# A change to a kernel

A Trainium2 kernel in raw Bass. Each change is traced through the code before it is run; then its result is given, and at the end why.

## The inputs

From the reference program:

~~~python
D_MODEL = 1024
BATCH = 1
SEQ = 512
DEPTH = 2
DEC_BATCH = 8
DEC_SEQ = 1
PAST_LEN = 4096
PAGE_SIZE = 128
N_EVEN = (DEPTH + 1) // 2
N_ODD = DEPTH // 2
CHUNK = 64
CONV_W = 4
EPS = 1e-6
DN_HEADS = 4
DN_DK = 128
DN_DV = 128
DN_QK = DN_HEADS * DN_DK
DN_V = DN_HEADS * DN_DV
DN_CONV_DIM = 2 * DN_QK + DN_V
SSM_HEADS = 8
SSM_P = 64
SSM_INNER = SSM_HEADS * SSM_P
SSM_GROUPS = 2
SSM_N = 128
SSM_CONV_DIM = SSM_INNER + 2 * SSM_GROUPS * SSM_N
MIX_EVEN = DN_V + SSM_INNER
IN_EVEN = DN_CONV_DIM + 2 * DN_HEADS + DN_V + SSM_INNER + SSM_CONV_DIM + SSM_HEADS
GLA_HEADS = 4
GLA_DK = 128
GLA_DV = 256
GLA_K = GLA_HEADS * GLA_DK
GLA_V = GLA_HEADS * GLA_DV
GLA_LR = 16
GLA_NORMALIZER = 16.0
IN_ODD = 2 * GLA_K + 2 * GLA_V + GLA_LR
PEER_HEADS = 8
PEER_DQ = 256
PEER_NKEYS = 128
PEER_TOPK = 16
PEER_N = PEER_NKEYS * PEER_NKEYS
PEER_BLOCK = 256
kernel_name = "hybrid_gdn_ssd_gla_peer_step"
~~~

The reference program's inputs, by name, type and shape:

~~~text
x_prompt: float32 [1, 512, 1024]
x_sample: float32 [8, 1, 1024]
state_dn_conv: float32 [1, 8, 3, 1536]
state_dn: float32 [1, 8, 4, 128, 128]
state_ssm_conv: float32 [1, 8, 3, 1024]
state_ssm: float32 [1, 8, 8, 64, 128]
state_gla: float32 [1, 8, 4, 128, 256]
ln_mix: float32 [2, 1024]
ln_ffn: float32 [2, 1024]
ln_final: float32 [1024]
w_in_even: float32 [1, 1024, 3600]
w_out_even: float32 [1, 1024, 1024]
dn_conv_w: float32 [1, 4, 1536]
dn_a_log: float32 [1, 4]
dn_dt_bias: float32 [1, 4]
dn_norm_w: float32 [1, 128]
ssm_conv_w: float32 [1, 4, 1024]
ssm_conv_b: float32 [1, 1024]
ssm_a_log: float32 [1, 8]
ssm_dt_bias: float32 [1, 8]
ssm_d: float32 [1, 8]
ssm_norm_w: float32 [1, 512]
w_in_odd: float32 [1, 1024, 3088]
gla_w_gate2: float32 [1, 16, 512]
gla_b_gate: float32 [1, 512]
gla_norm_w: float32 [1, 256]
w_out_odd: float32 [1, 1024, 1024]
peer_w_q: float32 [2, 1024, 2048]
peer_keys1: float32 [2, 8, 128, 128]
peer_keys2: float32 [2, 8, 128, 128]
peer_u: float32 [2, 16384, 1024]
peer_v: float32 [2, 16384, 1024]
~~~

## The kernel

This version passes the check below. Parts that the changes do not touch are left out, as marked.

~~~python
import concourse.bass as bass
from concourse import mybir
from contextlib import ExitStack
P = 128
D = 1024
KD = D // P
NP_TOK = 512
NS_TOK = 8
T = 520
EPS = 1e-6
NKEY = 128
TOPK = 16
PH = 8
# ... lines 14 to 27 left out
GEMMS = [("even_in", 28), ("even_out", 8), ("query0", 16), ("odd_in", 24), ("odd_out", 8), ("query1", 16)]
BLOCKS = dict(GEMMS)
BASE = {name: sum(b for _, b in GEMMS[:k]) for k, (name, _) in enumerate(GEMMS)}
NBLOCKS = sum(BLOCKS.values())
S = 4
PAIR_AT = (0, 256)
PAIR_N = (256, 264)
MAXN = 264
TILE_AT = (0, 128, 256, 384, 512)
ROWS = (P, P, P, P, NS_TOK)
ORDER = [(name, p) for names in (("even_in", "even_out", "query0"), ("odd_in", "odd_out", "query1"))
         for p in range(2) for name in names]
FIRST_BLOCK = {k: sum(BLOCKS[n] for n, _ in ORDER[:i]) for i, k in enumerate(ORDER)}
# ... lines 41 to 49 left out
TURNED = [g - n for g, n in enumerate(SUMMED)]
# ... lines 51 to 54 left out
GROUP = 2
def score_no(u, h=PH - 1):
    return h + 1 if u == 0 else PH + u
END = 1 << 30
# ... lines 59 to 66 stand in the diff
    return min(ODD_B + off, FIRST[7] - 1) if p else min(ODD_A + off, FIRST[5] - 1)
def topk_slot(u, off):
    at, _, limit = TOPK_AT[u]
    return -1 if u == 0 else min(at + off, limit)
def step_off(u, i):
# ... lines 72 to 83 stand in the diff
        self.slot = next(work, END)
    def upto(self, now):
        while self.slot <= now:
            self.slot = next(self.work, END)
def build_program(nc, io):
# ... lines 89 to 92 left out
    with ExitStack() as ctx:
        def sb(name, shape, dt=f32):
            return ctx.enter_context(nc.sbuf_tensor(name, shape, dt))
        sems = {}
        def sem(name):
            if name not in sems:
                sems[name] = ctx.enter_context(nc.semaphore(name))
            return sems[name]
        xT = sb("xT", [P, KD, T])
        wring = sb("wring", [P, WSLOTS, KD, P])
        masks = sb("masks", [P, NMASK, P])
# ... lines 104 to 110 stand in the diff
        glr_w = sb("glr_w", [P, KD, 16])
        small_b = sb("small_b", [P, 16])
        a_log = sb("a_log", [P, 12])
        head_w = sb("head_w", [P, 16])
        gate2 = sb("gate2", [17, 512])
        pack = sb("pack", [P, 144])
        ps = ctx.enter_context(nc.psum_tensor("ps", [P, 8, 512], f32))
        ident = masks[:, IDENT, :]
        ones = masks[:, ONES, :]
# ... lines 120 to 136 left out
        hT = sb("hT", [P, KD, MAXN])
# ... lines 138 to 141 left out
        KEEP = 8912
        keep = sb("keep", [P, KEEP])
        SCRATCH = 11400
        scratch = sb("scratch", [P, SCRATCH])
        class Region:
            def __init__(self, of, size, at=0):
                self.of, self.at, self.end = of, at, size
            def take(self, *shape, dt=f32):
                n = 1
                for x in shape:
                    n *= x
                v = self.of[:, self.at:self.at + n]
                self.at += n
                assert self.at <= self.end, (self.at, self.end)
                if dt != f32:
                    v = v.bitcast(dt)
                if len(shape) == 2:
                    v = v.rearrange("p (a b) -> p a b", a=shape[0])
                if len(shape) == 3:
                    v = v.rearrange("p (a b c) -> p a b c", a=shape[0], b=shape[1])
                return v
        ev = Region(keep, KEEP)
        conv = ev.take(20, MAXN)
        gz = ev.take(8, MAXN)
        hist = ev.take(20, 3)
        tail_c = ev.take(3, 20)
        g_raw = ev.take(5, 16)
        g_abs = ev.take(5, 16)
        g_sp = ev.take(5, 16)
        g12 = ev.take(5, 12)
        beta = ev.take(5, 4)
        neg_a = ev.take(12)
        norm_at = ev.at
# ... lines 175 to 180 stand in the diff
        temps = (scan_temps(Region(scratch, SCRATCH)),
                 scan_temps(Region(ring[:, :, :].rearrange("p r d -> p (r d)"), RING * 2 * D)))
        SCAN_BANKS = ((0, 1, 2, 3, 7), (4, 5, 6, 7, 3), (2, 3, 4, 5, 6))
        cv = Region(scratch, SCRATCH)
        buf_c = cv.take(3, 20, NS_TOK)
# ... lines 186 to 191 stand in the diff
        sm_ssm = sm.take(NS_TOK, 512)
        sm_r = sm.take(4, NS_TOK)
# ... lines 194 to 197 left out
        od = Region(keep, KEEP)
        oproj = od.take(24, MAXN)
# ... lines 200 to 205 left out
        nrt = nm.take(MAXN)
        ok = Region(scratch, SCRATCH)
# ... lines 208 to 211 left out
        sm_a2 = ok.take(4, NS_TOK)
        sm_q = ok.take(4, NS_TOK)
# ... lines 214 to 220 stand in the diff
        keys = tk.take(2 * PH, NKEY)
        score = tk.take(2 * PH, NKEY)
        eq = score.rearrange("p a b -> p (a b)").rearrange("p (h c) -> p h c", h=PH)
        cand_at = tk.at
        cand = tk.take(PH, TOPK * TOPK)
        late = Region(scratch, tk.at, cand_at)
# ... lines 227 to 275 left out
        def side_by_side(scan):
            first, second = Strand(scan(0)), Strand(scan(1))
# ... lines 278 to 299 left out
                        sp.wait_ge(sem("gemm_done"), b - WSLOTS + 1)
# ... lines 301 to 303 left out
        def _(pool):
            LAG = RING
            def even(p):
                def at(off):
                    return even_slot(p, off + LAG)
                if p:
                    yield at(E_IN + done_off("even_in", 19))
                    pool.wait_ge(sem("chosen"), 2)
# ... lines 312 to 314 left out
                    pool.dma_start(io["o_conv_s"], new_c).then_inc(sem("conv_stored"), 16)
                    pool.dma_start(io["o_conv_p"], tail_c).then_inc(sem("conv_stored"), 16)
# ... lines 317 to 345 left out
            def odd(p):
                def at(off):
# ... lines 348 to 383 left out
            for u, (L, t) in enumerate(UNITS):
                if t == S:
                    pool.wait_ge(sem("tail_chosen"), L + 1)
                elif u:
                    pool.wait_ge(sem("chosen"), u + 1)
# ... lines 389 to 402 left out
            pool.wait_ge(sem("conv_stored"), 32)
# ... lines 404 to 409 left out
        def _(pe):
            def mm(out, lhsT, rhs, start=True, stop=True):
                return pe.matmul(out, lhsT, rhs, start=start, stop=stop)
            def norm(k, p):
# ... lines 414 to 416 left out
                mm(ps[:, 2, 0:n], ones, nacc[:, 0:n]).then_inc(sem("ssq_ready"), 1)
            def first_scores(h):
                pe.wait_ge(sem("keys_loaded"), 16)
                pe.wait_ge(sem("gemm_free"), FIRST_BLOCK["query0", 0] + 2 * h + 2)
                if h >= 4:
                    pe.wait_ge(sem("score_ready"), score_no(0, h - 4))
# ... lines 423 to 428 stand in the diff
                pe.wait_ge(sem("h_ready") if norm is not None else sem("mix_ready"),
                           norm_no(norm, p) + 1 if norm is not None else 2 * (name == "odd_out") + p + 1)
                for j in range(BLOCKS[name]):
                    b = FIRST_BLOCK[name, p] + j
                    for c in range(KD):
                        if (KD * j + c) % RATE[name] == 0:
                            yield slot(p, off + (KD * j + c) // RATE[name])
                        if c == 0:
                            pe.wait_ge(sem(f"w_loaded{b % WSLOTS}"), 16 * (b // WSLOTS + 1))
                            if b >= 2:
# ... lines 439 to 444 stand in the diff
                        if j == BLOCKS[name] - 1:
                            first_scores(j // 2)
            def scan_even(n):
                slot = even_scan(n)
                q, m = n % 2, n // 2
                A, B, C, E, G = SCAN_BANKS[min(n, 2)]
                (dec, erow, nmat, qkt, kbt, kout, vb, pmat, xmat, vt, qi, xd, xo, nl, btk, eend, gct, egc, b_e, d_end) = temps[n == 1]
                kb, wt, vn = vt, vt, xmat
                at = 128 * (n % 2)
                def col(b):
                    return conv[:, b, at:at + P]
                yield slot(0)
# ... lines 457 to 463 stand in the diff
                    mm(ps[:, A + h // 4, (h % 4) * P:(h % 4 + 1) * P], g12[:, n, h:h + 1].to_broadcast([P, P]), causal)
                yield slot(3)
                mm(ps[:, G, 0:12], causal, g12[:, n, :])
                yield slot(4)
                for h in range(4):
                    last = mm(ps[:, E, h * P:(h + 1) * P], beta[:, n, h:h + 1].to_broadcast([P, P]), ident)
# ... lines 470 to 558 left out
            def sample_even():
# ... lines 560 to 600 left out
                for k in range(4):
                    yield slot(29 + k // 2)
                    for b in range(NS_TOK):
                        last = mm(ps[:, 5, 32 + k * 8 + b:32 + k * 8 + b + 1], sm_ssm[:, b, k * P:(k + 1) * P],
                                  conv[:, 18 + k // 2, c0 + b:c0 + b + 1])
                last.then_inc(sem("sm_y_mm"), 1)
            def even(p):
                n = PAIR_N[p]
# ... lines 609 to 651 stand in the diff
            def scan_odd(n):
                slot = odd_scan(n)
                i, at = n % 2, 128 * (n % 2)
# ... lines 655 to 660 left out
                pe.wait_ge(sem("gemm_free"), FIRST_BLOCK["odd_in", n // 2] + BLOCKS["odd_in"])
# ... lines 662 to 724 left out
            def odd(p):
# ... lines 726 to 728 left out
                pe.wait_ge(sem("htok_ready"), (4, 6)[p])
# ... lines 730 to 744 left out
                    yield from scan_odd(2 * p + i)
                if p:
# ... lines 747 to 763 stand in the diff
                for p in range(3):
                    yield from norm(4, p)
            def choice():
                for u, (L, t) in enumerate(UNITS):
                    rows, p = ROWS[t], t >= 2
                    at = TILE_AT[t] - PAIR_AT[p]
# ... lines 770 to 772 left out
                    pe.wait_ge(sem("gemm_free"), FIRST_BLOCK[name, int(p)] + BLOCKS[name])
                    if u:
                        pe.wait_ge(sem("htok_ready"), max(HTOK[0:u]))
# ... lines 776 to 781 left out
                    if u:
# ... lines 783 to 789 left out
                        last.then_inc(sem("score_mm"), 1)
                    if t != S:
                        yield topk_slot(u, 5)
                        pe.wait_ge(sem("score_ready"), score_no(u))
# ... lines 794 to 800 left out
                    if t == S:
# ... lines 802 to 807 left out
                        pe.wait_ge(sem("chosen"), u + 1)
# ... lines 809 to 821 left out
            for u, (L, t) in enumerate(UNITS):
                if t == S:
                    pe.wait_ge(sem("tail_chosen"), L + 1)
                    pe.wait_ge(sem("htok_ready"), max(HTOK[0:u + 2]))
# ... lines 826 to 849 left out
                rows = ROWS[t]
# ... lines 851 to 856 left out
        def _(act):
            def f(out, in_, func, **k):
                return act.activation(out, in_, func, **k)
            def square(k, p, c):
# ... lines 861 to 864 left out
                elif k % 2:
                    act.wait_ge(sem("gemm_free"), FIRST_BLOCK[("even_out", "odd_out")[k // 2], p] + c + 1)
# ... lines 867 to 870 left out
                f(nsq[:, c % 2, 0:n], xT[:, c, c0:c0 + n], ACT.Square).then_inc(sem("squares_ready"), 1)
            def root(k, p):
                n = norm_cols(k, p)[1]
                act.wait_ge(sem("ssq_ready"), norm_no(k, p) + 1)
                f(nrt[:, 0:n], ps[:, 2, 0:n], ACT.Sqrt, scale=1.0 / D, bias=eps[:, 0:1]).then_inc(sem("root_ready"), 1)
# ... lines 876 to 882 left out
            def copy(name, p, j, dst):
                b = FIRST_BLOCK[name, p] + j
                act.wait_ge(sem("gemm_done"), b + 1)
                f(dst, ps[:, 2 + b % 2, 0:PAIR_N[p]], ACT.Copy).then_inc(sem("gemm_free"), 1)
            def first_scores(h):
                act.wait_ge(sem("score_mm"), score_no(0, h))
                f(score[:, 2 * h:2 * h + 2, :].rearrange("p k i -> p (k i)"),
                  ps[:, 4 + h % 4, 0:2 * P], ACT.Copy).then_inc(sem("score_ready"), 1)
            def query_copies(L, p, slot, off):
                for j in range(2 * PH):
                    yield slot(p, off + done_off(f"query{L}", j) + 1)
                    if p and j == 0:
                        for name, count in ((("even_stored", 64),), (("gla_chunk_stored0", 32), ("gla_chunk_stored1", 32)))[L]:
                            act.wait_ge(sem(name), count)
                    copy(f"query{L}", p, j, query[:, j, 0:PAIR_N[p]])
                    if L == 0 and p == 0 and j >= 4 and j % 2 == 0:
                        first_scores(j // 2 - 2)
# ... lines 900 to 908 stand in the diff
                A, B, C, E, G = SCAN_BANKS[min(n, 2)]
                (dec, erow, nmat, qkt, kbt, kout, vb, pmat, xmat, vt, qi, xd, xo, nl, btk, eend, gct, egc, b_e, d_end) = temps[n == 1]
                kb, wt, vn = vt, vt, xmat
                yield slot(5)
                act.wait_ge(sem(f"dec_ready{q}"), m + 1)
                f(dec, dec, ACT.Exp)
                f(egc, gct, ACT.Exp)
                f(erow, ps[:, A:A + 3, :].rearrange("p b (h i) -> p (b h) i", h=4), ACT.Exp).then_inc(sem(f"erow_ready{q}"), 1)
                for l in range(1, LEVELS):
                    yield slot(12 + 3 * (l - 1))
                    act.wait_ge(sem(f"vt_mm{q}"), 6 * m + l)
                    f(vt, bank4(A), ACT.Copy).then_inc(sem(f"vt_ready{q}"), 1)
                yield slot(29)
                act.wait_ge(sem(f"end_mm{q}"), 4 * m + 1)
                f(wt, bank4(E), ACT.Copy, scale=-1.0).then_inc(sem(f"end_copied{q}"), 1)
                yield slot(30)
                act.wait_ge(sem(f"end_mm{q}"), 4 * m + 2)
                f(vn, bank4(A), ACT.Copy).then_inc(sem(f"end_copied{q}"), 1)
            def even(p):
                n = PAIR_N[p]
                yield from norm(0, p)
                for j in range(28):
                    yield even_slot(p, E_IN + done_off("even_in", j) + 1)
                    if j < 20:
# ... lines 933 to 935 left out
                        act.wait_ge(sem("gemm_done"), b + 1)
# ... lines 937 to 941 left out
                        copy("even_in", p, j, stage[:, j % 2, 3:3 + n])
                    else:
                        copy("even_in", p, j, gz[:, j - 20, 0:n])
                    if j % 4 == 1 and 4 < j < 24:
                        i = j // 4 - 1
# ... lines 947 to 952 stand in the diff
                if p:
# ... lines 954 to 980 stand in the diff
                    for i in range(2):
                        yield from scan_even(2 * p + i)
                if p:
                    yield even_slot(1, E_SAMPLE)
                    act.wait_ge(sem("even_group"), 5)
                    f(sm_val[0:NS_TOK, 0:12], g12[0:NS_TOK, 4, :], ACT.Exp).then_inc(sem("sm_exp"), 1)
                yield even_slot(p, E_MIX)
                act.wait_ge(sem("mixed"), p + 1)
                f(sq8[:, 0:4, 0:n], hT[:, 0:4, 0:n], ACT.Square).then_inc(sem("sq_ready"), 1)
# ... lines 990 to 998 stand in the diff
                slot = odd_scan(n)
                yield slot(1)
                act.wait_ge(sem("dm_ready"), n + 1)
                f(e_q, dm, ACT.Exp)
                f(e_k, dm, ACT.Exp, scale=-1.0)
                f(e_b, bt, ACT.Exp)
                f(dl, dl, ACT.Exp).then_inc(sem("exps_ready"), 1)
# ... lines 1006 to 1008 left out
            def odd(p):
# ... lines 1010 to 1020 left out
                f(gk2, gk2, ACT.Exp, scale=-1.0).then_inc(sem("act_gk"), 1)
                if p:
                    f(sm_a2, sm_a2, ACT.Exp, scale=-1.0).then_inc(sem("act_gk"), 1)
                act.wait_ge(sem("act_gk"), (1, 4)[p])
                f(gk2, gk2, ACT.Ln, bias=eps[:, 2:3]).then_inc(sem("act_gk"), 1)
                if p:
                    f(sm_a2, sm_a2, ACT.Ln, bias=eps[:, 2:3]).then_inc(sem("act_gk"), 1)
                    yield odd_slot(p, O_GK + 5)
                    act.wait_ge(sem("sm_gk"), 1)
                    f(sm_a, sm_a, ACT.Exp, scale=1.0 / 16).then_inc(sem("sm_alpha"), 1)
                for i in range(2):
                    yield from scan_odd(2 * p + i)
                    if i == 0:
                        yield odd_scan(2 * p)(8)
                        act.wait_ge(sem("gemm_free"), FIRST_BLOCK["odd_in", p] + 24)
                        f(oproj[:, 16:24, 0:n], oproj[:, 16:24, 0:n], ACT.Silu).then_inc(sem("gz_ready"), 1)
                yield odd_slot(p, O_MIX[p])
                act.wait_ge(sem("mixed"), 3 + p)
                if p:
                    act.wait_ge(sem("gla_chunk_stored0"), 32)
# ... lines 1041 to 1047 stand in the diff
                act.wait_ge(sem("params"), 16 * NLOADS)
                act.wait_ge(sem("eps_ready"), 1)
# ... lines 1050 to 1054 left out
            def choice():
                for u, (L, t) in enumerate(UNITS):
                    rows = ROWS[t]
# ... lines 1058 to 1062 left out
                    if u:
                        act.wait_ge(sem("score_mm"), score_no(u))
                        act.wait_ge(sem("chosen"), u)
# ... lines 1066 to 1069 left out
                    if t != S:
# ... lines 1071 to 1079 left out
                        last.then_inc(sem("htok_ready"), 1)
# ... lines 1081 to 1083 left out
                    f(v, v, ACT.Exp).then_inc(sem("best_exp"), 1)
# ... lines 1085 to 1087 left out
            for u, (L, t) in enumerate(UNITS):
                for k in range(COUNT[u]):
# ... lines 1090 to 1095 left out
                    f(gated[:, s:s + 1], act_v[:, s:s + 1], ACT.Copy, scale=gate).then_inc(sem("gated"), 1)
                    if not ASIDE[g]:
# ... lines 1098 to 1105 left out
                        f(dst, src, ACT.Copy, scale=gated[:, s:s + 1]).then_inc(sem("weighed"), 1)
# ... lines 1107 to 1113 left out
                rows = ROWS[t]
                f(otok[0:rows].rearrange("p (b i) -> p b i", b=2), ps[0:rows, 0:2, :], ACT.Copy).then_inc(sem("otok_ready"), 1)
            front.upto(END - 1)
        @block.vector
        def _(dve):
            tt, stt, tsc, cp = dve.tensor_tensor, dve.scalar_tensor_tensor, dve.tensor_scalar, dve.tensor_copy
            SUB, ADD, MUL = ALU.subtract, ALU.add, ALU.mult
            scale = float(P) ** -0.5
# ... lines 1122 to 1158 left out
            def residual(name, p, k):
                c0, n = PAIR_AT[p], PAIR_N[p]
                slot = norm_slot(k, p)
                for j in range(KD):
                    yield slot(done_off(name, j) + 1)
                    b = FIRST_BLOCK[name, p] + j
                    dve.wait_ge(sem("gemm_done"), b + 1)
                    x = xT[:, j, c0:c0 + n]
                    tt(x, ps[:, 2 + b % 2, 0:n], x, ADD).then_inc(sem("gemm_free"), 1)
# ... lines 1168 to 1172 left out
            def conv_block(p, j):
                b = FIRST_BLOCK["even_in", p] + j
                dve.wait_ge(sem("gemm_free"), b + 1)
# ... lines 1176 to 1184 left out
            def conv_sample():
# ... lines 1186 to 1188 left out
                dve.wait_ge(sem("chosen"), 2)
                tt(acc_c, x_new, wcol(3), MUL)
                cp(tail_c.rearrange("p k n -> p n k"), ends[:, :, 0:3])
                for k in range(3):
                    tt(tmp_c, buf_c[:, k], wcol(k), MUL)
                    dve.drain()
                    tt(acc_c, acc_c, tmp_c, ADD)
                    cp(new_c[:, k], x_new if k == 2 else buf_c[:, k + 1])
# ... lines 1197 to 1218 stand in the diff
                    cp(g_raw[0:NS_TOK, 4, :], ps[0:NS_TOK, 4, 32:48])
                signal("gates_read")
                tt(g_raw[:, r], g_raw[:, r], small_b[:, :].rearrange("p (a c) -> p a c", a=1).to_broadcast([P, count, 16]), ADD)
                dve.drain()
                stt(g_abs[:, r], g_raw[:, r], -1.0, g_raw[:, r], MUL, ALU.max)
                tsc(g_sp[:, r], g_raw[:, r], 0.0, None, ALU.max)
                signal("gates_abs")
            def gates_even_end(p):
                count = 2 + p
                r = slice(2 * p, 2 * p + count)
                dve.wait_ge(sem("gates_act"), p + 1)
                tt(g_sp[:, r], g_sp[:, r], g_abs[:, r], ADD)
                if p == 0:
                    tsc(neg_a, neg_a, -1.0, None, MUL)
                dve.drain()
                tt(g12[:, r], g_sp[:, r, 0:12], neg_a.rearrange("p (a c) -> p a c", a=1).to_broadcast([P, count, 12]), MUL)
                signal("g_ready")
            def scan_even(n):
                slot = even_scan(n)
                q, m = n % 2, n // 2
                A, B, C, E, G = SCAN_BANKS[min(n, 2)]
# ... lines 1240 to 1242 left out
                at = 128 * (n % 2)
# ... lines 1244 to 1326 left out
            def sample_even():
# ... lines 1328 to 1388 left out
                cp(hT[:, 4:8, S_], ps[:, 5, 32:64].rearrange("p (h b) -> p h b", h=4))
            def mix_even(p):
                n = PAIR_N[p]
                signal("mixed")
                yield even_slot(p, E_MIX)
                dve.wait_ge(sem("gz_ready"), p + 1)
                for k in range(4):
# ... lines 1396 to 1415 stand in the diff
                if p == 0:
                    dve.drain()
                    dve.memset(stage[:, :, 0:3], 0.0)
                for j in range(20):
# ... lines 1420 to 1432 stand in the diff
                else:
                    dve.wait_ge(sem("conv_stored"), 32)
# ... lines 1435 to 1443 stand in the diff
            def gates_odd(p):
                yield odd_slot(p, O_GK + 3)
# ... lines 1446 to 1449 left out
                stt(gk2, gk, -2.0, g2, MUL, ADD)
# ... lines 1451 to 1473 left out
            def scan_odd(n):
                slot = odd_scan(n)
                at = 128 * (n % 2)
# ... lines 1477 to 1510 left out
            def sample_odd():
# ... lines 1512 to 1514 left out
                tsc(sm_q, oproj[:, 0:4, 256:264], scale, None, MUL).then_inc(sem("sm_q_ready"), 1)
                dve.wait_ge(sem("sm_alpha"), 1)
                for q in range(4):
# ... lines 1518 to 1526 left out
                    for b in range(2):
                        yield slot(5 + 9 * q + b)
                        dve.wait_ge(sem("gla_rows"), q + 1)
                        for h in range(4):
                            s = sm_gla[q % 2][:, b * 4 + h, :]
                            o = 256 + 2 * q + b
                            stt(s, ps[:, 2 + 2 * b + h // 2, (h % 2) * 256:(h % 2) * 256 + 256], oproj[:, 4 + h, o:o + 1], s, MUL, ADD)
                    signal("gla_states_new")
                yield slot(11 + 27)
                dve.wait_ge(sem("gla_o_mm"), 4)
                cp(hT[:, :, 256:264], ps[:, 6, 0:64].rearrange("p (k b) -> p k b", k=8))
# ... lines 1538 to 1551 stand in the diff
                signal("mix_ready")
            def odd(p):
# ... lines 1554 to 1563 left out
            def mixers():
                for c, v in enumerate((EPS, P * EPS, 1.0)):
                    dve.memset(eps[:, c:c + 1], v)
                dve.memset(g_raw, 0.0)
# ... lines 1568 to 1573 stand in the diff
                    for p in range(2):
                        yield from layer(p)
                for p in range(3):
                    yield from norm(4, p)
            def topk_step(u, i):
                L, t = UNITS[u]
                rows = ROWS[t]
                R = slice(0, rows)
                if i == 0:
                    dve.wait_ge(sem("score_ready"), score_no(u))
# ... lines 1584 to 1642 left out
                elif i == 137:
                    dve.sem_inc(sem("chosen"), 1)
# ... lines 1645 to 1655 left out
            def first_choice(h):
                dve.wait_ge(sem("score_ready"), score_no(0, h + GROUP - 1))
                halves, heads = range(2 * h, 2 * h + 2 * GROUP), range(h, h + GROUP)
# ... lines 1659 to 1698 left out
                stt(picked[:, 0, cols], ids[:, 0, cols], float(NKEY), ids[:, 1, cols], MUL, ADD).then_inc(sem("first_picked"), 1)
            def sample_choice(u, L):
# ... lines 1701 to 1703 left out
                dve.wait_ge(sem("score_ready"), score_no(u))
# ... lines 1705 to 1794 left out
            for u, (L, t) in enumerate(UNITS):
                if t != S:
                    dve.wait_ge(sem("htok_ready"), HTOK[u])
# ... lines 1798 to 1802 left out
                for k in range(COUNT[u]):
# ... lines 1804 to 1813 left out
                    stt(x, x, 1.0, h, MUL, MUL, accum_out=pre[:, g % SMALL:g % SMALL + 1]).then_inc(sem("dotted"), 1)
# ... lines 1815 to 1850 left out
def kernel(**inp):
# ... lines 1852 to 1854 left out
    A = {k: np.asarray(v) for k, v in inp.items()}
    f = np.ascontiguousarray
    def rows(w):
# ... lines 1858 to 1864 left out
    qk, v_in, glr, og = np.split(wo, [1024, 2048, 2064], axis=1)
# ... lines 1866 to 1870 left out
    ins = dict(
# ... lines 1872 to 1878 left out
        small_w=rows(np.concatenate([a_in, dt_in, b_in], axis=1)),
        glr_w=rows(glr),
        head_w=np.concatenate([cols(A["dn_norm_w"][0]), cols(A["ssm_norm_w"][0]),
# ... lines 1882 to 1885 left out
        a_log=np.concatenate([A["dn_a_log"][0], A["ssm_a_log"][0]])[None],
# ... lines 1887 to 1917 left out
~~~

## The check

Each version is built for the chip and then run in the instruction-level simulator with its race detector on. The run must end, and the outputs must be finite and agree with the reference within bounds. A version can fail by a data race, a semaphore race, a deadlock, NaN or inf, wrong values, a read of memory that it has not written, or a refusal by the build. The simulator fills memory that was never written with NaN and refuses most reads of bytes that still belong to an earlier tile.

## Change 1, to the kernel above

~~~diff
--- before.py
+++ after.py
@@ -59,8 +59,8 @@
 EVEN_B, ODD_A, ODD_B = 0, 260, 521
 RATE = {"even_in": 6, "even_out": 6, "query0": 6, "odd_in": 4, "odd_out": 4, "query1": 4}
 LEAD = 2
-TOPK_AT = [(-1, 1, -1), (0, 4, 127), (213, 5, 255), (256, 5, 383), (290, 6, 511),
-           (432, 2, 519), (521, 5, 647), (732, 5, 775), (777, 6, 903), (793, 3, 911)]
+TOPK_AT = [(-1, 1, -1), (0, 4, 127), (211, 5, 255), (256, 5, 383), (290, 6, 511),
+           (434, 2, 519), (521, 5, 647), (734, 5, 775), (777, 6, 903), (793, 3, 911)]
 def even_slot(p, off):
     return min(EVEN_B + off, FIRST[2] - 1) if p else -1
 def odd_slot(p, off):
@@ -72,12 +72,14 @@
     return 5 + i // TOPK_AT[u][1]
 def done_off(name, j):
     return (KD * j + KD - 1) // RATE[name]
-E_NORM, E_IN, E_GATE, E_L2, E_SCAN, E_SCAN_LEN = 0, 8, 46, 52, 56, 37
-E_SAMPLE, E_MIX, E_OUT, E_QUERY = 130, 166, 173, 190
+E_NORM, E_IN, E_SCAN, E_SCAN_LEN = 0, 8, 50, 37
+E_SAMPLE, E_MIX, E_OUT, E_QUERY = 124, 160, 171, 188
 SKEW = 8
 O_NORM, O_IN, O_GK, O_SCAN, O_SCAN_LEN = 0, 13, 62, 70, 18
 O_SAMPLE = 106
-O_MIX, O_OUT, O_QUERY = (107, 148), (115, 156), (137, 178)
+O_MIX, O_OUT, O_QUERY = (107, 148), (117, 158), (139, 180)
+L2, SAMPLE_L2, MIX, ODD_MIX = (1, 3), 4, (2, 5), (6, 7)
+SQ_L2, SQ_SAMPLE, SQ_MIX, SQ_ODD = (1, 4), 5, (3, 7), (8, 9)
 class Strand:
     def __init__(self, work):
         self.work = work
@@ -104,7 +106,7 @@
         ln = sb("ln", [P, 5, KD])
         iota = sb("iota", [P, TOPK])
         oneh = sb("oneh", [P, NS_TOK * NS_TOK])
-        eps = sb("eps", [P, 4])
+        eps = sb("eps", [P, 6])
         conv_w = sb("conv_w", [P, 20, 4])
         conv_b = sb("conv_b", [P, 20])
         small_w = sb("small_w", [P, KD, 16])
@@ -175,6 +177,8 @@
         stage = ev.take(2, MAXN + 3)
         ends = ev.take(20, 3 + NS_TOK)
         x_new = ends[:, :, 3:3 + NS_TOK]
+        root_rows = ev.take(MAXN)
+        sample_sq = stage[:, 0, 0:8 * NS_TOK].rearrange("p (h b) -> p h b", h=8)
         def scan_temps(sc):
             return [sc.take(12, P), sc.take(12, P)] + [sc.take(4, P) for _ in range(11)] + \
                 [sc.take(4, 512), sc.take(2, P), sc.take(12), sc.take(12), sc.take(12), sc.take(4), sc.take(8)]
@@ -186,6 +190,7 @@
         new_c = cv.take(3, 20, NS_TOK)
         acc_c = cv.take(20, NS_TOK)
         tmp_c = cv.take(20, NS_TOK)
+        sq_qk = Region(scratch, SCRATCH, cv.at).take(8, 256)
         sq8 = Region(scratch, SCRATCH, 9000).take(8, MAXN)
         sm = Region(scratch, 9000)
         sm_dn = sm.take(32, P)
@@ -214,7 +219,6 @@
         og = Region(scratch, SCRATCH)
         sm_gla = [og.take(8, 256) for _ in range(2)]
         o_sq = og.take(8, MAXN)
-        o_r = og.take(4, MAXN)
         assert og.at <= ok.at - 96
         tk = Region(scratch, SCRATCH)
         query = tk.take(2 * PH, MAXN)
@@ -423,6 +427,35 @@
                 for k in (2 * h, 2 * h + 1):
                     last = mm(ps[:, 4 + h % 4, (k % 2) * P:(k % 2 + 1) * P], query[:, k, 0:P], keys[:, k, :])
                 last.then_inc(sem("score_mm"), 1)
+            def head_sums(out, squares, heads, first=True, final=True):
+                for i, h in enumerate(heads):
+                    last = mm(out, oneh[:, NS_TOK * h:NS_TOK * h + NS_TOK], squares(i),
+                              first and i == 0, final and i == len(heads) - 1)
+                if final:
+                    last.then_inc(sem("sums_ready"), 1)
+            def head_rows(outs, n):
+                for h, out in enumerate(outs):
+                    last = mm(out, ident[0:NS_TOK, h:h + 1].to_broadcast([NS_TOK, P]), root_rows[0:NS_TOK, 0:n])
+                last.then_inc(sem("rows_ready"), 1)
+            def even_gates(p, i):
+                if p and i == 0:
+                    pe.wait_ge(sem("htok_ready"), 2)
+                rows = NS_TOK if i == 2 else P
+                for c in range(KD):
+                    last = mm(ps[0:rows, 4, 16 * i:16 * i + 16], hT[:, c, i * P:i * P + rows], small_w[:, c, :],
+                              c == 0, c == KD - 1)
+                if i == 1 + p:
+                    last.then_inc(sem("gates_mm"), 1)
+            def beside_even_in(p, j):
+                if j in range(3, 5 + p):
+                    even_gates(p, j - 3)
+                if j == 14:
+                    pe.wait_ge(sem("sq_ready"), SQ_L2[p])
+                    head_sums(ps[0:NS_TOK, 5, 0:256], lambda b: sq_qk[:, b, :], range(8))
+                if j == 18:
+                    pe.wait_ge(sem("gates_read"), p + 1)
+                    pe.wait_ge(sem("inverse"), L2[p])
+                    head_rows([ps[:, 4 + b // 2, (b % 2) * 256:(b % 2) * 256 + 256] for b in range(8)], 256)
             def gemm(name, p, slot, off, norm):
                 n = PAIR_N[p]
                 yield slot(p, off)
@@ -439,6 +472,8 @@
                                 pe.wait_ge(sem("gemm_free"), b - 1)
                         last = mm(ps[:, 2 + b % 2, 0:n], wring[:, b % WSLOTS, c, :], hT[:, c, 0:n], c == 0, c == KD - 1)
                     last.then_inc(sem("gemm_done"), 1)
+                    if name == "even_in":
+                        beside_even_in(p, j)
                     if (name, p) == ("query0", 0) and j % 2 == 1:
                         if j > 1:
                             first_scores(j // 2 - 1)
@@ -457,7 +492,8 @@
                 pe.wait_ge(sem("g_ready"), n // 2 + 1)
                 if n != 1:
                     pe.wait_ge(sem("even_group"), n + 1)
-                pe.wait_ge(sem("l2_done"), 2 * (n // 2) + 2)
+                pe.wait_ge(sem("l2_done"), n // 2 + 1)
+                pe.wait_ge(sem("conv_silu"), 5 + 6 * (n // 2))
                 for h in range(12):
                     if h % 4 == 0:
                         yield slot(h // 4)
@@ -609,43 +645,28 @@
                 yield from norm(0, p)
                 yield from gemm("even_in", p, even_slot, E_IN, 0)
                 if p:
-                    pe.wait_ge(sem("htok_ready"), 2)
-                tiles = (0, 1) if p == 0 else (0, 1, 2)
-                for i in tiles:
-                    rows = NS_TOK if i == 2 else P
-                    for c in range(KD):
-                        if c % 4 == 0:
-                            yield even_slot(p, E_GATE + 2 * i + c // 4)
-                        last = mm(ps[0:rows, 4, 16 * i:16 * i + 16], hT[:, c, i * P:i * P + rows], small_w[:, c, :],
-                                  c == 0, c == KD - 1)
-                last.then_inc(sem("gates_mm"), 1)
-                for r in range(2):
-                    yield even_slot(p, E_L2 + 2 * r)
-                    pe.wait_ge(sem("gates_read"), p + 1)
-                    pe.wait_ge(sem("sq_ready"), 4 * p + r + 1)
-                    if r:
-                        pe.wait_ge(sem("roots_ready"), 4 * p + r)
-                    for b in range(4):
-                        last = mm(ps[:, 4 + b, 0:n], ones, sq8[:, 4 * r + b, 0:n])
-                    last.then_inc(sem("sums_ready"), 1)
+                    yield even_slot(p, E_SCAN)
+                    pe.wait_ge(sem("sq_ready"), SQ_SAMPLE)
+                    head_sums(ps[0:NS_TOK, 7, 0:NS_TOK], lambda b: sample_sq[:, b, :], range(8))
                 if p == 0:
                     side_by_side(scan_even)
                 else:
-                    for i in range(2):
-                        yield from scan_even(2 * p + i)
-                if p:
+                    yield from scan_even(2)
+                    yield even_slot(p, E_SCAN + E_SCAN_LEN)
+                    pe.wait_ge(sem("inverse"), SAMPLE_L2)
+                    head_rows([ps[:, 7, 64 + NS_TOK * h:64 + NS_TOK * h + NS_TOK] for h in range(8)], NS_TOK)
+                    yield from scan_even(3)
                     yield from sample_even()
-                yield even_slot(p, E_MIX)
+                yield even_slot(p, E_MIX + 3)
                 pe.wait_ge(sem("mixed"), p + 1)
-                pe.wait_ge(sem("sq_ready"), 4 * p + 3)
-                for b in range(4):
-                    last = mm(ps[:, 4 + b, 0:n], ones, sq8[:, b, 0:n])
-                last.then_inc(sem("sums_ready"), 1)
-                yield even_slot(p, E_MIX + 1)
-                pe.wait_ge(sem("sq_ready"), 4 * p + 4)
-                for b in range(4):
-                    last = mm(ps[:, 2 + b // 2, 0:n], ones, sq8[:, 4 + b, 0:n], b % 2 == 0, b % 2 == 1)
-                last.then_inc(sem("sums_ready"), 1)
+                pe.wait_ge(sem("sq_ready"), SQ_MIX[p] - 1)
+                head_sums(ps[0:NS_TOK, 4, 0:n], lambda b: sq8[:, b, 0:n], range(4), final=False)
+                yield even_slot(p, E_MIX + 4)
+                pe.wait_ge(sem("sq_ready"), SQ_MIX[p])
+                head_sums(ps[0:NS_TOK, 4, 0:n], lambda b: sq8[:, 4 + b, 0:n], (4, 4, 5, 5), first=False)
+                yield even_slot(p, E_MIX + 8)
+                pe.wait_ge(sem("inverse"), MIX[p])
+                head_rows([ps[:, b, 0:n] for b in (4, 5, 6, 7, 2, 3)], n)
                 yield from gemm("even_out", p, even_slot, E_OUT, None)
                 yield from norm(1, p)
                 yield from gemm("query0", p, even_slot, E_QUERY, 1)
@@ -747,17 +768,17 @@
                     yield from sample_odd()
                 yield odd_slot(p, O_MIX[p])
                 pe.wait_ge(sem("mixed"), 3 + p)
-                pe.wait_ge(sem("sq_ready"), 9 + p)
-                for b in range(8):
-                    if b == 4:
-                        yield odd_slot(p, O_MIX[p] + 1)
-                    last = mm(ps[:, 4 + b // 2, 0:n], ones, o_sq[:, b, 0:n], b % 2 == 0, b % 2 == 1)
-                last.then_inc(sem("sums_ready"), 1)
+                pe.wait_ge(sem("sq_ready"), SQ_ODD[p])
+                head_sums(ps[0:NS_TOK, 4, 0:n], lambda b: o_sq[:, b, 0:n], (0, 0, 1, 1, 2, 2, 3, 3))
+                yield odd_slot(p, O_MIX[p] + 6)
+                pe.wait_ge(sem("inverse"), ODD_MIX[p])
+                head_rows([ps[:, 4 + h, 0:n] for h in range(4)], n)
                 yield from gemm("odd_out", p, odd_slot, O_OUT[p], None)
                 yield from norm(3, p)
                 yield from gemm("query1", p, odd_slot, O_QUERY[p], 3)
             def mixers():
                 pe.wait_ge(sem("params"), 16 * NLOADS)
+                pe.wait_ge(sem("eps_ready"), 1)
                 for layer in (even, odd):
                     for p in range(2):
                         yield from layer(p)
@@ -900,9 +921,19 @@
                 if L == 0 and p == 0:
                     first_scores(PH - 2)
                     first_scores(PH - 1)
-            def roots(count, out, in_, scale, e):
+            def roots(count, in_, scale, bias):
                 act.wait_ge(sem("sums_ready"), count)
-                f(out, in_, ACT.Sqrt, scale=scale, bias=eps[:, e:e + 1]).then_inc(sem("roots_ready"), 1)
+                f(root_rows[0:NS_TOK, 0:in_.shape[1]], in_, ACT.Sqrt, scale=scale, bias=bias).then_inc(sem("roots_ready"), 1)
+            R8 = slice(0, NS_TOK)
+            def gates_even(p):
+                r = slice(2 * p, 2 * p + 2 + p)
+                act.wait_ge(sem("gates_abs"), p + 1)
+                f(g_abs[:, r], g_abs[:, r], ACT.Exp, scale=-1.0).then_inc(sem("gates_exp"), 1)
+                if p == 0:
+                    f(neg_a, a_log[:, :], ACT.Exp)
+                act.wait_ge(sem("gates_exp"), p + 1)
+                f(g_abs[:, r], g_abs[:, r], ACT.Ln, bias=eps[:, 2:3])
+                f(beta[:, r], g_raw[:, r, 12:16], ACT.Sigmoid).then_inc(sem("gates_act"), 1)
             def scan_even(n):
                 slot = even_scan(n)
                 q, m = n % 2, n // 2
@@ -947,6 +978,15 @@
                         act.wait_ge(sem("conv_done"), 20 * p + 4 * i + 4)
                         x = conv[:, 4 * i:4 * i + 4, 0:256]
                         f(x, x, ACT.Silu).then_inc(sem("conv_silu"), 1)
+                    if j == 8:
+                        gates_even(p)
+                    if j == 10:
+                        act.wait_ge(sem("conv_silu"), 6 * p + 2)
+                        if p:
+                            act.wait_ge(sem("score_mm"), score_no(1))
+                        f(sq_qk, conv[:, 0:8, 0:256], ACT.Square).then_inc(sem("sq_ready"), 1)
+                    if j == 14:
+                        roots(L2[p], ps[R8, 5, 0:256], eps[R8, 3:4], eps[R8, 4:5])
                 yield even_slot(p, E_IN + done_off("even_in", 27) + 2)
                 act.wait_ge(sem("gemm_free"), FIRST_BLOCK["even_in", p] + 28)
                 f(gz[:, :, 0:n], gz[:, :, 0:n], ACT.Silu).then_inc(sem("gz_ready"), 1)
@@ -954,27 +994,11 @@
                     act.wait_ge(sem("conv_done"), 41)
                     x = conv[:, :, 256:264]
                     f(x, x, ACT.Silu).then_inc(sem("conv_silu"), 1)
-                yield even_slot(p, E_L2 - 1)
-                act.wait_ge(sem("conv_silu"), 5 + 6 * p)
                 if p:
-                    act.wait_ge(sem("chosen"), 2)
-                    act.wait_ge(sem("conv_stored"), 32)
-                f(sq8[:, 0:4, 0:n], conv[:, 0:4, 0:n], ACT.Square).then_inc(sem("sq_ready"), 1)
-                yield even_slot(p, E_L2)
-                f(sq8[:, 4:8, 0:n], conv[:, 4:8, 0:n], ACT.Square).then_inc(sem("sq_ready"), 1)
-                r = slice(2 * p, 2 * p + 2 + p)
-                yield even_slot(p, E_L2 + 1)
-                roots(4 * p + 1, sq8[:, 0:4, 0:n], ps[:, 4:8, 0:n], float(P), 1)
-                yield even_slot(p, E_L2 + 2)
-                act.wait_ge(sem("gates_abs"), p + 1)
-                f(g_abs[:, r], g_abs[:, r], ACT.Exp, scale=-1.0).then_inc(sem("gates_exp"), 1)
-                if p == 0:
-                    f(neg_a, a_log[:, :], ACT.Exp)
-                act.wait_ge(sem("gates_exp"), p + 1)
-                f(g_abs[:, r], g_abs[:, r], ACT.Ln, bias=eps[:, 2:3])
-                f(beta[:, r], g_raw[:, r, 12:16], ACT.Sigmoid).then_inc(sem("gates_act"), 1)
-                yield even_slot(p, E_L2 + 3)
-                roots(4 * p + 2, sq8[:, 4:8, 0:n], ps[:, 4:8, 0:n], 1.0, 0)
+                    act.wait_ge(sem("conv_silu"), 11)
+                    f(sample_sq, conv[:, 0:8, 256:264], ACT.Square).then_inc(sem("sq_ready"), 1)
+                    yield even_slot(p, E_SCAN + 2)
+                    roots(SAMPLE_L2, ps[R8, 7, 0:NS_TOK], eps[R8, 3:4], eps[R8, 4:5])
                 if p == 0:
                     side_by_side(scan_even)
                 else:
@@ -990,9 +1014,8 @@
                 yield even_slot(p, E_MIX + 1)
                 act.wait_ge(sem("ssm_gated"), p + 1)
                 f(sq8[:, 4:8, 0:n], hT[:, 4:8, 0:n], ACT.Square).then_inc(sem("sq_ready"), 1)
-                roots(4 * p + 3, sq8[:, 0:4, 0:n], ps[:, 4:8, 0:n], 1.0 / P, 0)
-                yield even_slot(p, E_MIX + 2)
-                roots(4 * p + 4, sq8[:, 4:6, 0:n], ps[:, 2:4, 0:n], 1.0 / 256, 0)
+                yield even_slot(p, E_MIX + 4)
+                roots(MIX[p], ps[R8, 4, 0:n], eps[R8, 5:6], eps[R8, 0:1])
                 yield from norm(1, p)
                 yield from query_copies(0, p, even_slot, E_QUERY)
             def scan_odd(n):
@@ -1041,7 +1064,7 @@
                     act.wait_ge(sem("gla_chunk_stored1"), 32)
                 f(o_sq[:, :, 0:n], hT[:, :, 0:n], ACT.Square).then_inc(sem("sq_ready"), 1)
                 yield odd_slot(p, O_MIX[p] + 2)
-                roots(9 + p, o_r[:, :, 0:n], ps[:, 4:8, 0:n], 1.0 / 256, 0)
+                roots(ODD_MIX[p], ps[R8, 4, 0:n], 1.0 / 256, eps[R8, 0:1])
                 yield from norm(3, p)
                 yield from query_copies(1, p, odd_slot, O_QUERY[p])
             def mixers():
@@ -1197,22 +1220,19 @@
                     dve.drain()
                 tt(conv[:, :, 256:264], acc_c, conv_b[:, :].rearrange("p (n a) -> p n a", a=1).to_broadcast([P, 20, NS_TOK]), ADD)
                 signal("conv_done")
-            def l2_scale(p, r):
-                n = PAIR_N[p]
-                for b in range(0, 4, 2):
-                    yield even_slot(p, E_L2 + 2 + 2 * r + b // 2)
-                    if b == 0:
-                        dve.wait_ge(sem("roots_ready"), 4 * p + r + 1)
-                    v = sq8[:, 4 * r + b:4 * r + b + 2, 0:n]
-                    dve.reciprocal(v, v)
-                    dve.drain()
-                    x = conv[:, 4 * r + b:4 * r + b + 2, 0:n]
-                    tt(x, x, v, MUL)
+            def inverse(count, n):
+                dve.wait_ge(sem("roots_ready"), count)
+                r = root_rows[0:NS_TOK, 0:n]
+                dve.reciprocal(r, r).then_inc(sem("inverse"), 1)
+            def l2_scale(p):
+                dve.wait_ge(sem("rows_ready"), L2[p])
+                for b in range(0, 8, 4):
+                    x = conv[:, b:b + 4, 0:256]
+                    tt(x, x, ps[:, 4 + b // 2:6 + b // 2, :].rearrange("p a (c i) -> p (a c) i", c=2), MUL)
                 signal("l2_done")
             def gates_even(p):
                 count = 2 + p
                 r = slice(2 * p, 2 * p + count)
-                yield even_slot(p, E_GATE + 2 * count)
                 dve.wait_ge(sem("gates_mm"), p + 1)
                 cp(g_raw[:, 2 * p:2 * p + 2, :], ps[:, 4, 0:32].rearrange("p (n c) -> p n c", n=2))
                 if p:
@@ -1396,20 +1416,17 @@
                     stt(hT[:, 4 + k, 0:n], conv[:, 12 + k, 0:n], head_w[:, 5 + k:6 + k], hT[:, 4 + k, 0:n], MUL, ADD)
                 dve.drain()
                 tt(hT[:, 4:8, 0:n], hT[:, 4:8, 0:n], gz[:, 4:8, 0:n], MUL).then_inc(sem("ssm_gated"), 1)
-                for b in range(0, 6, 2):
-                    yield even_slot(p, E_MIX + 2 + b // 2)
-                    dve.wait_ge(sem("roots_ready"), 4 * p + 3 + b // 4)
-                    v = sq8[:, b:b + 2, 0:n]
-                    dve.reciprocal(v, v)
-                    dve.drain()
-                    if b < 4:
-                        x = hT[:, b:b + 2, 0:n]
-                        tt(x, x, v, MUL)
-                        dve.drain()
-                        stt(x, x, head_w[:, 0:1], gz[:, b:b + 2, 0:n], MUL, MUL)
+                yield even_slot(p, E_MIX + 2)
+                dve.wait_ge(sem("sq_ready"), SQ_MIX[p] - 1)
+                x = hT[:, 0:4, 0:n]
+                stt(x, x, head_w[:, 0:1], gz[:, 0:4, 0:n], MUL, MUL)
                 yield even_slot(p, E_MIX + 5)
+                inverse(MIX[p], n)
+                yield even_slot(p, E_MIX + 8)
+                dve.wait_ge(sem("rows_ready"), MIX[p])
+                tt(x, x, ps[:, 4:8, 0:n], MUL)
                 for k in range(4):
-                    stt(hT[:, 4 + k, 0:n], hT[:, 4 + k, 0:n], head_w[:, 1 + k:2 + k], sq8[:, 4 + k // 2, 0:n], MUL, MUL)
+                    stt(hT[:, 4 + k, 0:n], hT[:, 4 + k, 0:n], head_w[:, 1 + k:2 + k], ps[:, 2 + k // 2, 0:n], MUL, MUL)
                 signal("mix_ready")
             def even(p):
                 yield from norm(0, p)
@@ -1420,13 +1437,20 @@
                     yield even_slot(p, E_IN + done_off("even_in", j) + 2)
                     dve.drain()
                     conv_block(p, j)
+                    if j == 6:
+                        gates_even(p)
+                    if j == 10:
+                        gates_even_end(p)
+                    if j == 14:
+                        inverse(L2[p], 256)
+                    if j == 18:
+                        l2_scale(p)
                 if p:
                     yield even_slot(p, E_IN + done_off("even_in", 22) + 2)
                     conv_sample()
-                yield from gates_even(p)
-                yield from l2_scale(p, 0)
-                gates_even_end(p)
-                yield from l2_scale(p, 1)
+                if p:
+                    yield even_slot(p, E_SCAN + 3)
+                    inverse(SAMPLE_L2, NS_TOK)
                 if p == 0:
                     dve.memset(state[:, :], 0.0)
                     signal("even_group")
@@ -1435,9 +1459,12 @@
                 if p == 0:
                     side_by_side(scan_even)
                 else:
-                    for i in range(2):
-                        yield from scan_even(2 * p + i)
-                if p:
+                    yield from scan_even(2)
+                    yield even_slot(p, E_SCAN + E_SCAN_LEN + 3)
+                    dve.wait_ge(sem("rows_ready"), SAMPLE_L2)
+                    x = conv[:, 0:8, 256:264]
+                    tt(x, x, ps[:, 7, 64:128].rearrange("p (h b) -> p h b", h=8), MUL)
+                    yield from scan_even(3)
                     yield from sample_even()
                 yield from mix_even(p)
                 yield from residual("even_out", p, 1)
@@ -1538,14 +1565,15 @@
             def mix_odd(p):
                 n = PAIR_N[p]
                 signal("mixed")
-                for b in range(0, 4, 2):
-                    yield odd_slot(p, O_MIX[p] + 3 + b // 2)
-                    dve.wait_ge(sem("roots_ready"), 9 + p)
-                    dve.reciprocal(o_r[:, b:b + 2, 0:n], o_r[:, b:b + 2, 0:n])
-                    dve.drain()
-                    for k in range(2 * b, 2 * b + 4):
-                        stt(hT[:, k, 0:n], hT[:, k, 0:n], head_w[:, 9 + k % 2:10 + k % 2], o_r[:, k // 2, 0:n], MUL, MUL)
-                yield odd_slot(p, O_MIX[p] + 5)
+                yield odd_slot(p, O_MIX[p] + 3)
+                inverse(ODD_MIX[p], n)
+                for k in range(8):
+                    if k % 4 == 0:
+                        yield odd_slot(p, O_MIX[p] + 6 + k // 4)
+                    if k == 0:
+                        dve.wait_ge(sem("rows_ready"), ODD_MIX[p])
+                    stt(hT[:, k, 0:n], hT[:, k, 0:n], head_w[:, 9 + k % 2:10 + k % 2], ps[:, 4 + k // 2, 0:n], MUL, MUL)
+                yield odd_slot(p, O_MIX[p] + 7)
                 dve.wait_ge(sem("gz_ready"), 3 + p)
                 dve.drain()
                 tt(hT[:, :, 0:n], hT[:, :, 0:n], oproj[:, 16:24, 0:n], MUL)
@@ -1568,6 +1596,11 @@
                 dve.memset(oneh[:, :], 0.0)
                 dve.drain()
                 dve.memset(oneh[:, 0:NS_TOK * NS_TOK:NS_TOK + 1], 1.0)
+                for c, (low, high) in enumerate(((float(P), 1.0), (P * EPS, EPS), (1.0 / P, 1.0 / 256))):
+                    dve.memset(eps[:, 3 + c:4 + c], high)
+                dve.drain()
+                for c, (low, high) in enumerate(((float(P), 1.0), (P * EPS, EPS), (1.0 / P, 1.0 / 256))):
+                    dve.memset(eps[0:4, 3 + c:4 + c], low)
                 signal("eps_ready")
                 dve.wait_ge(sem("params"), 16 * NLOADS)
                 for layer in (even, odd):
~~~

### Trace

1. Hunks in diff order.
   - `TOPK_AT`, `E_*`, `O_*`: issue slots only. New count tables `L2`, `SAMPLE_L2`, `MIX`, `ODD_MIX`, `SQ_*`.
   - `eps` widens from 4 to 6 columns.
   - `root_rows` (264 floats) joins `ev` in `keep`; `sample_sq` aliases `stage[:, 0, 0:64]`.
   - `sq_qk` (8x256) sits after `tmp_c` in `scratch`; `o_r` goes.
   - PE: `head_sums`, `head_rows`, `even_gates`, `beside_even_in`, banks 4 to 7 beside `even_in`. `scan_even` waits on `l2_done` and `conv_silu`.
   - PE `even`/`odd`: sums into 8 rows, rows broadcast back, new semaphore chains `sums_ready`, `inverse`, `rows_ready`. PE waits on `eps_ready`.
   - ACT: `roots` writes `root_rows`; `gates_even` moves to j == 8, the q/k squares to j == 10, the q/k root to j == 14; sample squares later.
   - DVE: `l2_scale`, `mix_even`, `mix_odd` read row factors from PSUM; gates and L2 move into the `even_in` loop; `eps` columns 3 to 5 are set.

2. Space of `root_rows`. conv 5280, gz 2112, hist 60, tail_c 60, three gate arrays 240, g12 60, beta 20 and neg_a 12 give `norm_at` = 7844. stage 534 and ends 220 lead to 8598, and `root_rows` ends at 8862, below `KEEP` = 8912 (50 floats left). It may alias the norm buffers, whose lines are partly left out. The L2 root on ACT waits on `sums_ready`, which PE raises after its `h_ready` wait, so the norm before it has finished if `h_ready` is raised after the last norm read.

3. Does `oneh` do what `head_sums` needs? `oneh[:, 0:64:9]` puts ones at 0, 9, ..., 63, so columns 8h to 8h+7 hold a one only at column h. Output row h gets the sum over 128 partitions of block h, and other rows gain zero. `head_rows` uses K = 8 with `ident[0:8, h:h+1]` broadcast to 128 columns, which copies row h to all partitions. Both are legal shapes: 8, 256 or 264 columns within one bank.

4. Scales. DVE sets columns 3 to 5 to `high` on all partitions, drains, then sets partitions 0 to 3 to `low`. Rows 0 to 3 become sqrt(128·ss + 128·EPS), and rows 4 to 7 sqrt(ss + EPS). For the mix, rows 0 to 3 use 1/128 and rows 4 and 5 use 1/256. Rows 6 and 7 hold sqrt(EPS), finite and unused. The values agree with the removed arithmetic.

5. Do the new counts line up? `sq_ready`: pair 0 gives 1 (L2), 2 and 3 (mix); pair 1 gives 4, 5 (sample), 6 and 7; odd gives 8 and 9. This equals `SQ_L2` (1,4), `SQ_SAMPLE` 5, `SQ_MIX` (3,7), `SQ_ODD` (8,9). `sums_ready`, `roots_ready`, `inverse` and `rows_ready` each go L2 1, mix 2, L2 3, sample 4, mix 5, odd 6 and 7, as the tables say.

6. Pair 0 of `even_in`, by hand. PE issues gates after j = 3 and 4; DVE reads them at j = 6; ACT does the gate activations at j = 8, DVE ends them at j = 10. ACT raises `conv_silu` where `j % 4 == 1 and 4 < j < 24`: j = 5, 9, 13, 17, 21, five times. At j = 10 ACT waits for `6 * 0 + 2` = 2, met by j = 5 and 9. Squares then raise `sq_ready` 1, PE at j = 14 sums into bank 5, ACT roots it, DVE inverts after its block 14, and PE at j = 18 broadcasts into banks 4 to 7 after `gates_read` and `inverse` 1. Every wait there points backward.

7. `l2_scale` takes `conv[:, b:b+4, 0:256]` and two PSUM banks viewed as [P, 4, 256]: one PSUM tensor input, as the Trainium skill's PSUM page allows VectorE. It waits on `rows_ready`, and the squares were read before that.

8. What value does `conv_silu` hold entering pair 1? The sample SiLU that also raises it stands under `if p:` after `act.wait_ge(sem("conv_done"), 41)`, so pair 0 skips it. Pair 0 leaves 5. This fits the removed wait `5 + 6 * p`: 5 for pair 0, and 5 + 5 + 1 = 11 after pair 1.

9. Pair 1 at j == 10. The line is `act.wait_ge(sem("conv_silu"), 6 * p + 2)`, hence 8. ACT has raised the semaphore at j = 5 (to 6) and j = 9 (to 7). The eighth increment belongs to j = 13, later in the same ACT `for j` loop. Could something else raise it? The printed writers are the block SiLU and the sample SiLU. Lines 933-935 and 937-941 are left out, but the printed end total of 11 leaves no room for a further increment that the scan's `5 + 6 * (n // 2)` would tolerate with exact meaning.

10. Could ACT run j = 13 past the wait? The Trainium skill's architecture page gives each engine its own instruction stream, and its PSUM page calls the ScalarE queue strict FIFO. A blocked wait holds everything behind it. The interleaving of `front` with the expert work changes what lies between, but within this generator j = 10 precedes j = 13. So ACT stops with `conv_silu` at 7, waiting for 8.

11. What follows: PE and DVE stop for lack of `gemm_free` increments from ACT copies. No other engine raises `conv_silu` on a printed line, so the circle does not open.

12. Other places, briefly. `sample_sq` overwrites `stage` after `conv_done` 41, so the block reads are over. `sq_qk` at 1280 to 3328 lies under `query`; pair 1 waits `score_mm` at `score_no(1)` = 9 before writing. In `mix_even`, the `stt` on `x` waits for the squares, and the later `tt` follows `rows_ready`, reached through `inverse`. `mix_odd` drains before the last multiply.

13. Weighing. The printed lines of pair 0 show no race, and the new operands checked are legal. The one certain fault is the pair 1 wait for 8 where only 7 can have been reached; it depends on no timing. The forecast is a hang in the second `even_in` pass, with ACT waiting for an increment queued behind its own wait.

Verdict before the run: it deadlocks (chance of passing: 4 in 100).

### Result

The version failed with a data race.

~~~text
PsumBankConflict: PSUM bank conflict (core 0): PE WRITE(ps) and the earlier Activation READ(ps) both use PSUM bank 2, partitions 0-31, and nothing orders them: the earlier instruction is Activation instruction #87 and engine PE is only synchronized with Activation instructions through #86.
Prior Instruction I-11561 : ACT Activation wait:S[gemm_done]>=27 out=[dt.float32@keep_set+6864:[[8912, 128], [1, 256]]] in=[dt.float32@ps_set+1024:[[4096, 128], [1, 256]], 0, 1, 0] func=ActivationFunctionType.Copy  update:S[gemm_free]++1
Current Instruction I-5079 :  PE Matmult out=[dt.float32@ps_set+1024:[[4096, 128], [1, 128]]] in=[dt.float32@masks_set+256:[[1536, 128], [1, 128]], dt.float32@keep_set+7760:[[8912, 128], [0, 128]]] start_tensor_calc=True stop_tensor_calc=True tile_size=(128, 128) tile_position=(0, 0) 
~~~

## Trying a fix

The earlier instruction is ACT's `copy` of `even_in` block 26, pair 0: it waits for `gemm_done` 27 and reads bank 2 into `gz[:, 6]` (keep 6864). The current one is PE's `scan_even(0)` matmul for h = 8: `g12[:, 0, 8]` is keep 7760, output bank A + 2 = 2. PE's last `gemm_free` wait, before block 27, asks for 26, so it covers copies through block 25. The removed second `l2_done` followed ACT's roots, issued after all copies; now `l2_scale` runs at j == 18, and `conv_silu` 5 comes at j = 21. The scan needs `gemm_free` 28, in pair 1 80; one wait in `scan_even` serves both, as `scan_odd` does. Steps 8 to 10 show a separate count slip: `6 * p + 2` must be `5 * p + 2`.

~~~diff
--- before.py
+++ after.py
@@ -495,4 +495,5 @@
                 pe.wait_ge(sem("l2_done"), n // 2 + 1)
                 pe.wait_ge(sem("conv_silu"), 5 + 6 * (n // 2))
+                pe.wait_ge(sem("gemm_free"), FIRST_BLOCK["even_in", n // 2] + BLOCKS["even_in"])
                 for h in range(12):
                     if h % 4 == 0:
@@ -982,5 +983,5 @@
                         gates_even(p)
                     if j == 10:
-                        act.wait_ge(sem("conv_silu"), 6 * p + 2)
+                        act.wait_ge(sem("conv_silu"), 5 * p + 2)
                         if p:
                             act.wait_ge(sem("score_mm"), score_no(1))
~~~

The new wait puts every `even_in` copy out of banks 2 and 3 before the scan's first matmul; ACT's copies need nothing from the scan, so no circle arises. In pair 1 the squares now wait for 7, reached at j = 9. The remaining risk is whatever the first race hid: pair 1 work in banks 4 to 7 beside the expert choice, `sq_qk` over `query`, and orderings in left-out scan lines that the removed waits once supplied. Chance of passing: 72 in 100.

The patched version passed the check.

The pass confirms that the patched version's waits satisfy the check; it was not run on a chip. The `gemm_free` wait cures the race and keeps the early squares. For n = 0 it stands earlier than the banks need: the matmuls of h = 0 to 7 write banks 0 and 1, so there the wait could stand just before h = 8. The two edits ran together, so the `5 * p + 2` hunk has no run of its own.

## Why change 1 failed

The rule is in the message and on the Trainium skill's PSUM page: a TensorE write and a ScalarE read in one bank and quadrant must be ordered. There an overlap raises `PSUM_COLLISION` and can spoil the read, so on a chip the run could end with that error and wrong data; it was not run there.

Before the change, ACT squared q and k after its own wait for all 28 blocks, so PE's L2 wait on `sq_ready` ordered the scan behind every copy.

For the second fault: a wait may not need an increment that its own engine issues later in its queue.

The trace in hindsight. No step visited the banks of `scan_even` against the last `even_in` copies. Step 1 listed the changed waits there, but nothing compared `A, B, C, E, G = SCAN_BANKS[min(n, 2)]`, banks 0, 1, 2, 3 and 7 for n = 0, with `ps[:, 2 + b % 2, 0:n]`. Nor were the waits that left with the removed L2 block listed. Step 6 checked only that pair 0's waits point backward, which bears on deadlock, and step 13's remark that pair 0's printed lines "show no race" is false. So is its claim that the pair 1 wait is "the one certain fault": the run ended in pair 0, by the race and not by the forecast hang.

Steps 8 to 10 hold by the printed lines. The hang they describe is a second fault, met later than this race, so no run showed it; the patched version removes both.

To carry over. When a step that another engine's wait depended on moves earlier in its queue, or the wait is removed, list the accesses that the wait used to cover, and check that each later access that conflicts with one of them is still ordered after it. In PSUM, two engines conflict by bank and quadrant, not by address.
